# Feed-forward tile loop: fixed slots for the high weight halves, and a later place for the S4 split and the gated product

A Trainium2 kernel in Tile, reviewed for correctness before it was run.

## The reference

~~~python
import jax, jax.numpy as jnp
from jax import lax
import numpy as np
D_MODEL = 1024
BATCH = 1
SEQ = 512
DEPTH = 2
CHUNK = 64
N_A_LAYERS = DEPTH // 2
N_B_LAYERS = DEPTH - N_A_LAYERS
HEAD_DIM = 64
N_MIX_HEADS = (3 * D_MODEL // 4) // HEAD_DIM
D_MIX = N_MIX_HEADS * HEAD_DIM
N_MEM_HEADS = 4
D_MEMQ = D_MODEL - D_MIX
N_MEM = 256
LORA_W = 64
LORA_A = 64
LORA_V = 32
LORA_G = 128
LN_X_EPS = 64e-5
RMS_EPS = 1e-6
LEFT_CHUNKS = 8
BAND = (LEFT_CHUNKS + 1) * CHUNK
PAD_LEN = LEFT_CHUNKS * CHUNK
REL_CLIP = 256
REL_TABLE = CHUNK + REL_CLIP
D_FF = 256 * ((8 * D_MODEL // 3 + 255) // 256)
CONV_W = 3
kernel_name = 'hybrid_rwkv7_chunkattn_yoco_mem'
def rms_norm(x, g):
    xf = x.astype(jnp.float32)
    y = xf * lax.rsqrt(jnp.mean(xf * xf, axis=-1, keepdims=True) + RMS_EPS)
    return (y * g.astype(jnp.float32)).astype(x.dtype)
def token_shift(x):
    return jnp.pad(x[:, :-1], ((0, 0), (1, 0), (0, 0)))
def wkv7_scan(r, w, k, v, a, b):
    bsz, _, nh, hd = r.shape
    xs = tuple(jnp.swapaxes(t, 0, 1) for t in (r, w, k, v, a, b))
    def step(state, inp):
        r_t, w_t, k_t, v_t, a_t, b_t = inp
        sa = jnp.einsum('bhvk,bhk->bhv', state, a_t)
        state = (state * w_t[:, :, None, :] + sa[..., None] * b_t[:, :, None, :]
                 + v_t[..., None] * k_t[:, :, None, :])
        return state, jnp.einsum('bhvk,bhk->bhv', state, r_t)
    s0 = jnp.zeros((bsz, nh, hd, hd), jnp.float32)
    _, ys = lax.scan(step, s0, xs)
    return jnp.swapaxes(ys, 0, 1)
def rwkv7_time_mix(h, p_rkv, mu_rkv, mu_x, w0, w1, w2, a0, a1, a2, g1, g2,
                   k_k, k_a, r_k, lnx_w, lnx_b, v_first, v_res):
    bsz, seq, _ = h.shape
    f32 = jnp.float32
    dh = token_shift(h) - h
    xw = h + dh * mu_x[0]
    xa = h + dh * mu_x[1]
    xg = h + dh * mu_x[2]
    p_r, p_k, p_v = jnp.split(p_rkv, 3, axis=-1)
    r = p_r + (token_shift(p_r) - p_r) * mu_rkv[0]
    k = p_k + (token_shift(p_k) - p_k) * mu_rkv[1]
    v = p_v + (token_shift(p_v) - p_v) * mu_rkv[2]
    if v_res is None:
        v_first = v
    else:
        mu_v, v0, v1, v2 = v_res
        xv = h + dh * mu_v
        v = v + (v_first - v) * jax.nn.sigmoid(v0 + (xv @ v1) @ v2)
    w_log = (-jax.nn.softplus(-(w0 + jnp.tanh(xw @ w1) @ w2)) - 0.5).astype(f32)
    decay = jnp.exp(-jnp.exp(w_log))
    a = jax.nn.sigmoid(a0 + (xa @ a1) @ a2).astype(f32)
    g = jax.nn.sigmoid(xg @ g1) @ g2
    def heads(t):
        return t.astype(f32).reshape(bsz, seq, N_MIX_HEADS, HEAD_DIM)
    def per_head(p):
        return p.astype(f32).reshape(N_MIX_HEADS, HEAD_DIM)
    r_h, k_h, v_h, w_h, a_h = heads(r), heads(k), heads(v), heads(decay), heads(a)
    kk = k_h * per_head(k_k)
    kk = kk / jnp.maximum(jnp.sqrt(jnp.sum(kk * kk, axis=-1, keepdims=True)), 1e-12)
    k_h = k_h * (1.0 + (a_h - 1.0) * per_head(k_a))
    y = wkv7_scan(r_h, w_h, k_h, v_h, -kk, kk * a_h)
    mean = jnp.mean(y, axis=-1, keepdims=True)
    var = jnp.mean(jnp.square(y - mean), axis=-1, keepdims=True)
    y = (y - mean) * lax.rsqrt(var + LN_X_EPS) * per_head(lnx_w) + per_head(lnx_b)
    y = y + jnp.sum(r_h * k_h * r_k.astype(f32), axis=-1, keepdims=True) * v_h
    out = y.reshape(bsz, seq, D_MIX).astype(h.dtype) * g
    return out, v_first
def rel_bias_band(table):
    i = jnp.arange(CHUNK)[:, None]
    j = jnp.arange(BAND)[None, :]
    dist = i + PAD_LEN - j
    idx = jnp.clip(dist, -(CHUNK - 1), REL_CLIP) + (CHUNK - 1)
    return table[:, idx].astype(jnp.float32)
def chunk_attention(q, k_pad, v_pad, bias):
    bsz, nh, seq, hd = q.shape
    n_chunks = seq // CHUNK
    scale = HEAD_DIM ** -0.5
    neg = jnp.finfo(jnp.float32).min
    def one_chunk(c):
        start = c * CHUNK
        qc = lax.dynamic_slice_in_dim(q, start, CHUNK, axis=2)
        kc = lax.dynamic_slice_in_dim(k_pad, start, BAND, axis=2)
        vc = lax.dynamic_slice_in_dim(v_pad, start, BAND, axis=2)
        s = jnp.einsum('bhqd,bhkd->bhqk', qc, kc).astype(jnp.float32) * scale + bias
        kpos = start - PAD_LEN + jnp.arange(BAND)
        s = jnp.where(kpos >= 0, s, neg)
        p = jax.nn.softmax(s, axis=-1).astype(vc.dtype)
        return jnp.einsum('bhqk,bhkd->bhqd', p, vc)
    o = lax.map(one_chunk, jnp.arange(n_chunks))
    return o.transpose(1, 0, 3, 2, 4).reshape(bsz, seq, nh * hd)
def memory_attention(q_mem, mem_n, w_mem_kv):
    bsz, seq, _ = q_mem.shape
    k_m, v_m = jnp.split(mem_n @ w_mem_kv, 2, axis=-1)
    q = q_mem.reshape(bsz, seq, N_MEM_HEADS, HEAD_DIM)
    k = k_m.reshape(bsz, -1, N_MEM_HEADS, HEAD_DIM)
    v = v_m.reshape(bsz, -1, N_MEM_HEADS, HEAD_DIM)
    s = jnp.einsum('bshd,bmhd->bhsm', q, k).astype(jnp.float32) * HEAD_DIM ** -0.5
    p = jax.nn.softmax(s, axis=-1).astype(v.dtype)
    return jnp.einsum('bhsm,bmhd->bshd', p, v).reshape(bsz, seq, D_MEMQ)
def conv_glu(h, w_in, conv_w, conv_b, w_out):
    seq = h.shape[1]
    gate, val = jnp.split(h @ w_in, 2, axis=-1)
    gp = jnp.pad(gate, ((0, 0), (CONV_W - 1, 0), (0, 0)))
    conv = conv_b + sum(conv_w[j] * gp[:, j:j + seq] for j in range(CONV_W))
    return (jax.nn.gelu(conv, approximate=False) * val) @ w_out
def setup_inputs(seed: int = 0) -> dict:
    key = jax.random.key(seed)
    ks = iter(jax.random.split(key, 48))
    f32 = jnp.float32
    D = D_MODEL
    NA, NB = N_A_LAYERS, N_B_LAYERS
    NV = max(NA - 1, 0)
    def nrm(shape, scale):
        return jax.random.normal(next(ks), shape, f32) * scale
    def gain(shape):
        return 1.0 + nrm(shape, 0.02)
    def unif(shape):
        return jax.random.uniform(next(ks), shape, f32)
    n = jnp.arange(D_MIX, dtype=f32) / (D_MIX - 1)
    w0_base = -6.5 + 5.0 * n ** 0.85
    return {
        'x': nrm((BATCH, SEQ, D), 1.0),
        'mem': nrm((BATCH, N_MEM, D), 1.0),
        'mem_norm': gain((D,)),
        'ln1': gain((DEPTH, D)),
        'ln2': gain((DEPTH, D)),
        'w_out': nrm((DEPTH, D, D), D ** -0.5),
        'w_mem_kv': nrm((DEPTH, D, 2 * D_MEMQ), D ** -0.5),
        'ffn_in': nrm((DEPTH, D, 2 * D_FF), D ** -0.5),
        'ffn_conv': nrm((DEPTH, CONV_W, D_FF), CONV_W ** -0.5),
        'ffn_conv_b': nrm((DEPTH, D_FF), 0.02),
        'ffn_out': nrm((DEPTH, D_FF, D), D_FF ** -0.5),
        'a_w_in': nrm((NA, D, 3 * D_MIX + D_MEMQ), D ** -0.5),
        'a_mu_rkv': unif((NA, 3, D_MIX)),
        'a_mu_x': unif((NA, 3, D)),
        'a_w0': w0_base[None, :] + nrm((NA, D_MIX), 0.1),
        'a_w1': nrm((NA, D, LORA_W), D ** -0.5),
        'a_w2': nrm((NA, LORA_W, D_MIX), 0.1 * LORA_W ** -0.5),
        'a_a0': nrm((NA, D_MIX), 0.1),
        'a_a1': nrm((NA, D, LORA_A), D ** -0.5),
        'a_a2': nrm((NA, LORA_A, D_MIX), 0.1 * LORA_A ** -0.5),
        'a_g1': nrm((NA, D, LORA_G), D ** -0.5),
        'a_g2': nrm((NA, LORA_G, D_MIX), LORA_G ** -0.5),
        'a_k_k': 0.85 + nrm((NA, D_MIX), 0.02),
        'a_k_a': gain((NA, D_MIX)),
        'a_r_k': nrm((NA, N_MIX_HEADS, HEAD_DIM), 0.1),
        'a_lnx_w': gain((NA, D_MIX)),
        'a_lnx_b': nrm((NA, D_MIX), 0.02),
        'a_mu_v': unif((NV, D)),
        'a_v0': 1.0 + nrm((NV, D_MIX), 0.1),
        'a_v1': nrm((NV, D, LORA_V), D ** -0.5),
        'a_v2': nrm((NV, LORA_V, D_MIX), 0.1 * LORA_V ** -0.5),
        'ln_kv': gain((D,)),
        'w_kv': nrm((D, 2 * D_MIX), D ** -0.5),
        'b_w_in': nrm((NB, D, D_MIX + D_MEMQ), D ** -0.5),
        'b_rel': nrm((NB, N_MIX_HEADS, REL_TABLE), 0.2),
        'ln_f': gain((D,)),
    }
def reference(x, mem, mem_norm, ln1, ln2, w_out, w_mem_kv, ffn_in, ffn_conv, ffn_conv_b,
              ffn_out, a_w_in, a_mu_rkv, a_mu_x, a_w0, a_w1, a_w2, a_a0, a_a1, a_a2,
              a_g1, a_g2, a_k_k, a_k_a, a_r_k, a_lnx_w, a_lnx_b, a_mu_v, a_v0, a_v1, a_v2,
              ln_kv, w_kv, b_w_in, b_rel, ln_f):
    bsz, seq, _ = x.shape
    mem_n = rms_norm(mem, mem_norm)
    v_first = None
    k_pad = v_pad = None
    for layer in range(DEPTH):
        if layer < N_A_LAYERS:
            i = layer
            h = rms_norm(x, ln1[layer])
            p = h @ a_w_in[i]
            v_res = None if i == 0 else (a_mu_v[i - 1], a_v0[i - 1], a_v1[i - 1], a_v2[i - 1])
            mix, v_first = rwkv7_time_mix(
                h, p[..., :3 * D_MIX], a_mu_rkv[i], a_mu_x[i], a_w0[i], a_w1[i], a_w2[i],
                a_a0[i], a_a1[i], a_a2[i], a_g1[i], a_g2[i], a_k_k[i], a_k_a[i], a_r_k[i],
                a_lnx_w[i], a_lnx_b[i], v_first, v_res)
            q_mem = p[..., 3 * D_MIX:]
        else:
            j = layer - N_A_LAYERS
            if j == 0:
                k_s, v_s = jnp.split(rms_norm(x, ln_kv) @ w_kv, 2, axis=-1)
                def to_band(t):
                    t = t.reshape(bsz, seq, N_MIX_HEADS, HEAD_DIM).transpose(0, 2, 1, 3)
                    return jnp.pad(t, ((0, 0), (0, 0), (PAD_LEN, 0), (0, 0)))
                k_pad, v_pad = to_band(k_s), to_band(v_s)
            h = rms_norm(x, ln1[layer])
            p = h @ b_w_in[j]
            q = p[..., :D_MIX].reshape(bsz, seq, N_MIX_HEADS, HEAD_DIM).transpose(0, 2, 1, 3)
            mix = chunk_attention(q, k_pad, v_pad, rel_bias_band(b_rel[j]))
            q_mem = p[..., D_MIX:]
        mo = memory_attention(q_mem, mem_n, w_mem_kv[layer])
        x = x + jnp.concatenate([mix, mo], axis=-1) @ w_out[layer]
        x = x + conv_glu(rms_norm(x, ln2[layer]), ffn_in[layer], ffn_conv[layer],
                         ffn_conv_b[layer], ffn_out[layer])
    return rms_norm(x, ln_f)
_drawn_inputs = setup_inputs
def setup_inputs(seed=0):
    import zlib
    import numpy as np
    out = dict(_drawn_inputs(seed))
    spreads = {}
    factors = {'mem_norm': 8.0,
     'ln1': 3.005,
     'ln2': 2.725,
     'ffn_conv_b': 3.866,
     'a_w1': 8.0,
     'a_w2': 8.0,
     'a_k_k': 25.558,
     'a_k_a': 5.244,
     'a_lnx_w': 5.522,
     'a_lnx_b': 13.948,
     'ln_kv': 8.0,
     'b_rel': 3.491,
     'ln_f': 8.642}
    for name, (base, spread) in spreads.items():
        noise = np.random.default_rng([zlib.crc32(name.encode()), seed]).standard_normal(out[name].shape)
        drawn = base * np.exp(spread * noise) if base else spread * noise
        out[name] = __import__('jax').numpy.asarray(drawn.astype(out[name].dtype))
    for name, factor in factors.items():
        out[name] = (out[name] * factor).astype(out[name].dtype)
    return out
~~~

## The kernel before

This version passed the check below.

Parts that the change does not touch are left out, as marked.

~~~python
import math
from contextlib import ExitStack
import numpy as np
import concourse.bass as bass
import concourse.tile as tile
from concourse import mybir
from concourse._compat import with_exitstack
F32 = mybir.dt.float32
F32R = mybir.dt.float32r
AF = mybir.ActivationFunctionType
ALU = mybir.AluOpType
AX = mybir.AxisListType
I32 = mybir.dt.int32
PSUM = bass.MemoryType.PSUM
P = 128
S = 512
KD = 8
NPAIR = 6
NFF = 22
NMEM = 256
NCH = 8
RMS_EPS = 1e-6
LN_X_EPS = 64e-5
WIDE_K, WIDE_Y = (2, 3), (1, 2)
RS_K = 0.7232077432987396
RS_B, RS_C = -0.653698263378653, 0.8934251408618696
RS_D, RS_E = -3.069160394934084, 2.756275598910502
_VEC = [
# ... lines 29 to 37 left out
VOFF = {}
# ... lines 39 to 42 left out
NVEC = _o
_CST = [("ident", 128), ("ones_d", 2), ("blk1", 128), ("blkc", 128), ("hs1", 2), ("hsm", 2),
        ("m1", 128), ("i64", 64), ("x0", 128)]
COFF = {}
# ... lines 47 to 50 left out
NCST = _o
# ... lines 52 to 73 left out
def weave(gens, tc=None):
    live = [[g[0], float(g[1]), 0.0, 0.0, g[2] if len(g) > 2 else 0, None] for g in gens]
    now = 0.0
    while live:
        free = [e for e in live if e[5] is None or e[5]()]
        ready = [e for e in free if e[3] <= now]
        if not ready:
# ... lines 81 to 89 left out
            continue
        if callable(y):
            e[5] = y
            continue
        cost, wait = y if isinstance(y, tuple) else (y, 0)
        now += cost
        e[2] += cost
        e[3] = now + wait
W_AT = {"whi0": 0, "whi1": 32, "whi2": 0, "wlo0": 32, "wlo1": 0, "wlo2": 32}
W_NARROW = 16
@with_exitstack
def trunk_kernel(ctx, tc, A, out):
    nc = tc.nc
    PE, V, SC, GP = nc.tensor, nc.vector, nc.scalar, nc.gpsimd
    cp = ctx.enter_context(tc.tile_pool(name="cp", bufs=1))
    wp = ctx.enter_context(tc.tile_pool(name="wp", bufs=3))
    dp = ctx.enter_context(tc.tile_pool(name="dp", bufs=1, space=bass.MemoryType.DRAM))
    turns, held = {"whi": 0, "wlo": 0}, set()
    def wtile(name, dt=F32R, tag=None, at=None):
        if name in turns:
            n = turns[name]
            while (name, n) in held:
                n = (n + 1) % 3
            turns[name] = (n + 1) % 3
            tag = f"{name}{n}"
            at = W_AT[tag] if at is None else at
        else:
            at = at or 0
        t = wp.tile([P, 1056], dt, name=name, tag=tag or name, bufs=1 if name in turns else 2)
        return t[:, at:at + 1024]
    banks = {}
    def open_banks(stack, **n):
        for k, b in n.items():
            banks[k] = stack.enter_context(tc.tile_pool(name="ps" + k, bufs=b, space=PSUM))
    open_banks(ctx, D=2)
    cst = cp.tile([P, NCST], F32, name="cst")
    vec = cp.tile([P, NVEC + 28], F32, name="vec")[:, :NVEC]
    r1h = cp.tile([P, KD, S], F32R, name="r1h", tag="r1h")
    r1l = cp.tile([P, KD, S], F32R, name="r1l", tag="r1l")
    acc = cp.tile([P, S], F32, name="acc")
    rho = cp.tile([P, S], F32, name="rho")
    rc = cp.tile([P, 12], F32, name="rc")[:, :4]
    def C(name, lo=0, n=None):
        o, w = COFF[name]
        return cst[:, o + lo:o + lo + (w if n is None else n)]
    def Vc(name, i):
        return vec[:, VOFF[name][0] + i:VOFF[name][0] + i + 1]
    def ps_d(shape=(P, S)):
        return banks["D"].tile(list(shape), F32, name="psd", tag="psd")
    def ps_s(shape=(P, S)):
        return banks["S"].tile(list(shape), F32, name="pss", tag="pss")
    def ps_l(shape=(P, S)):
        return banks["L"].tile(list(shape), F32, name="psl", tag="psl")
    def ps_f():
        return banks["F"].tile([P, S], F32, name="psf", tag="psf")
    def ups():
        return ps_s((P, 8, 64))
    def open_tmp(stack, n):
        banks["tmp"] = stack.enter_context(tc.tile_pool(name="ep", bufs=n))
    def tmp(dt=F32, shape=(P, S)):
        return banks["tmp"].tile(list(shape), dt, name="tmp", tag="tmp")
    lo_on = [0]
    raw_at = [None]
    def split_w(raw, n, src=None, pin=lambda i: i, first=False, hold=False):
        hi = wtile("whi")
        lo = wtile("wlo")
        high = lambda: pin(SC.copy(hi[:, :n], raw))
        def low():
            if src is not None:
                pin(SC.activation(lo[:, :n], raw, AF.Copy, scale=-1.0))
                GP.dma_start(lo[:, :n], src, accum_op=ALU.add)
            else:
                pin(V.tensor_tensor(lo[:, :n], raw, hi[:, :n], op=ALU.subtract))
        first, second = (low, high) if first else (high, low)
        first()
        if hold:
            return hi, lo, second
        second()
        return hi, lo
    def raw_w(src, n=1024):
        raw = wtile("wraw", F32)
        raw_at[0] = nc.sync.dma_start(raw[:, :n], src)
        return raw[:, :n]
    def load_w(src, n=1024, lo=None):
        return split_w(raw_w(src, n), n, src if (lo_on[0] if lo is None else lo) else None)
    def mm3(ps, wh, wl, ah, al, start, stop):
        PE.matmul(ps, wh, ah, start=start, stop=False)
# ... lines 177 to 179 left out
    KO = [0, 2, 4, 6, 1, 3, 5, 7]
# ... lines 181 to 183 left out
    def dense(ps, units, act, order=None, start=True, stop=True):
        ks = [(w, j, k) for w, kk in units for j, k in enumerate(kk)]
        if order is not None:
            ks = [next(q for q in ks if q[2] == k) for k in order]
        for n, ((wh, wl), j, k) in enumerate(ks):
            ah, al = act(k)
            PE.matmul(ps, wh[:, j * P:(j + 1) * P], ah, start=start and n == 0, stop=False)
            dense_at[0] = PE.matmul(ps, wh[:, j * P:(j + 1) * P], al, start=False, stop=False)
            yield 432
        for n, ((wh, wl), j, k) in enumerate(ks):
            dense_at[0] = PE.matmul(ps, wl[:, j * P:(j + 1) * P], act(k)[0], start=False,
                                    stop=stop and n == len(ks) - 1)
            if n % 2 or n == len(ks) - 1:
                yield 432 if n % 2 else 216
# ... lines 198 to 205 left out
    def rsqrt_small(pool, a, n, r=None):
        if r is None:
            r = pool.tile([P, 8], F32, name="rsq", tag="rsq")
        y, q, u = (pool.tile([P, 8], F32, name="rsq" + x, tag="rsq" + x) for x in "yqu")
# ... lines 210 to 218 left out
    def rsqrt_steps(pool, a, n):
        r = pool.tile([P, 8], F32, name="rsq", tag="rsq")
        q = pool.tile([P, 8], F32, name="rsq2", tag="rsq2")
# ... lines 222 to 227 left out
    def norm_tile(src, m, gain, h_, l_):
        if gain is not None and m == KD - 1:
            scaled_split(src, m, gain, h_, l_)
        sq = acc if m == 0 else tmp()
        SC.activation(sq[:], src, AF.Square)
        if m:
            V.tensor_tensor(acc[:], acc[:], sq[:], op=ALU.add)
        if gain is not None and m < KD - 1:
            scaled_split(src, m, gain, h_, l_)
    def scaled_split(src, m, gain, h_, l_):
# ... lines 238 to 240 left out
    na, nr = (cp.tile([P, 8], F32, name=n_) for n_ in ("na", "nr"))
    def norm_steps(acc_, rho_, n=4, rc_=None, tied=False, apart=False, into=(None, None), root=None):
# ... lines 243 to 248 left out
        a = into[0] or cp.tile([P, 8], F32, name="rha", tag="rha")
        V.tensor_scalar(a[:, :n], ps[:, 0:2 * n:2], RMS_EPS, None, op0=ALU.add)
        r = root(cp, a[:, :n], n) if root else rsqrt_small(cp, a[:, :n], n, into[1])
        if rc_ is not None:
            V.tensor_copy(rc_[:, :n], r[:, :n])
        yield n * 220, 4000
# ... lines 255 to 265 left out
    def mem_attention(l, score, cost, dst, pr_tile, pt_tile):
        prs, pts = {}, {}
        def rows(f, hh):
            st = cp.tile([P, 16], F32, name="mst", tag="mst", bufs=2)
# ... lines 270 to 334 left out
    def ffn(l, hp, U, T, new_x, xT, after=None, tokens=None):
        (Uh, Ul), (Th, Tl) = U, T
        gain = f"ln2_{l}"
        sp = hp.tile([P, 7, S], F32, name="sp", tag="sp")
        hid32 = {j: sp[:, j] for j in range(7)}
        XU = lambda o, h: [tuple(t[:, 2 * k + o, h * 256:h * 256 + 256] for t in (Uh, Ul)) for k in range(4)]
        XT = lambda i: [tuple(t[:, 2 * k + i // 2, i % 2 * 256:i % 2 * 256 + 256] for t in (Th, Tl)) for k in range(4)]
        def prod(ps, w, x, late=False):
            (wh, wl), o, *ol = w
            ol = ol[0] if ol else o
            for ks in ((0, 1, 2), (3,)) if late else (range(4),):
                for k in ks:
                    for n in range(2):
                        PE.matmul(ps, wh[:, o + k * P:o + k * P + P], x[k][n], start=k == n == 0, stop=False)
                for k in ks:
                    PE.matmul(ps, wl[:, ol + k * P:ol + k * P + P], x[k][0], start=False, stop=k == 3)
        pinned = [True]
        def keep(ins):
            return tc.keep_in_program_order(ins) if pinned[0] else ins
        h1, h2 = slice(0, 256), slice(256, 512)
        G1, S2, G2, V2, S3, S1, V1 = range(7)
        S4 = V1
        class Seven:
            def __init__(self, j):
                self.j = j
            def load(self):
                self.raw = hp.tile([P, 7, S], F32, name="raw", tag="raw", bufs=2)
                self.second = A["ffn_in"][l, self.j].rearrange("a p s -> p a s")[:, :, S:2 * S]
                nc.sync.dma_start(self.raw[:, G2:V2 + 1], self.second)
                for o, a in ((V1, 1), (G1, 0)):
                    nc.sync.dma_start(self.raw[:, o], A["ffn_in"][l, self.j, a][:, 0:S])
            def pair(self, o):
                return self.raw[:, o:o + 2].rearrange("p a s -> p (a s)")
            def rest_apart(self):
                self.lows = [tmp(F32R) for _ in range(2)]
                for n, low in enumerate(self.lows):
                    SC.activation(low[:], self.raw[:, G2 + n], AF.Copy, scale=-1.0)
                    GP.dma_start(low[:], self.second[:, n], accum_op=ALU.add)
            def rest(self):
                self.low = wtile("wlv", tag="wraw", at=W_NARROW)
                keep(SC.activation(self.low[:], self.pair(G2), AF.Copy, scale=-1.0))
                GP.dma_start(self.low[:].rearrange("p (a s) -> p a s", a=2), self.second, accum_op=ALU.add)
            def sums(self):
                raw = self.raw
                keep(V.tensor_tensor(raw[:, S3:S1 + 1], raw[:, G1:V2 + 1:3],
                                     raw[:, V1:V1 + 1].to_broadcast([P, 2, S]), op=ALU.add))
            def sum2(self):
                raw = self.raw
                keep(V.tensor_tensor(raw[:, S2], raw[:, S1], raw[:, G1], op=ALU.add))
            def sum4(self):
                raw = self.raw
                keep(V.tensor_tensor(raw[:, S4], raw[:, S2], raw[:, G2], op=ALU.add))
            def sum4_apart(self):
                keep(SC.copy(self.raw[:, S4], self.raw[:, S2]))
                GP.dma_start(self.raw[:, S4], self.second[:, 0], accum_op=ALU.add)
            def high(self, what, n=1024):
                hi = wtile("whi", at=W_NARROW)
                keep(SC.copy(hi[:, :n], self.pair(what) if n > S else self.raw[:, what]))
                return hi
            def lower(self, what, hi, n=1024):
                lo = wtile("wlo", at=W_NARROW)
                keep(V.tensor_tensor(lo[:, :n], self.pair(what) if n > S else self.raw[:, what], hi[:, :n], op=ALU.subtract))
                return hi, lo
            def end1(self):
                g, f4 = self.g, self.f4
                keep(V.tensor_tensor(g[:], g[:], f4[:], op=ALU.add))
            def endr(self):
                keep(V.tensor_tensor(self.g[:], self.g[:], rho[:], op=ALU.mult))
            def endt(self):
                keep(SC.activation(x32[self.j % 2][:, 7], self.g[:], AF.Copy, scale=Vc(f"cw0_{l}", self.j)))
            def end3b(self):
                keep(V.scalar_tensor_tensor(self.c[:, 2:S], self.g[:, 0:S - 2], Vc(f"cw0_{l}", self.j), self.c[:, 2:S],
                                            op0=ALU.mult, op1=ALU.add))
            def endd(self):
                GP.dma_start(self.c[:, 2:S], x32[self.j % 2][:, 7, 0:S - 2], accum_op=ALU.add)
# ... lines 410 to 414 left out
            def end4(self):
                keep(SC.activation(self.c[:], self.c[:], AF.Gelu))
            def end5(self):
                keep(V.tensor_tensor(hid32[self.j], self.v[:], self.c[:], op=ALU.mult))
            def frame(self, prev2, prev, nxt, norm=None, ending=None):
                first = prev is None
                if nxt:
                    nxt.load()
                f1, f2, f3, self.f4 = (ps_f() for _ in range(4))
                g = self.g = tmp()
                prod(f1[:, h1], (self.gs, 0), XU(0, 0))
                if first:
                    hv = self.hv
                    self.h31 = self.high(S3)
                else:
                    hv = self.high(G2)
                keep(SC.copy(g[:, h1], f1[:, h1]))
                if first:
                    prod(self.f4[:, h1], ((hv, self.lows[0]), 0), XU(1, 0), True)
                if norm and not first:
                    run(norm)
                w31 = self.lower(S3, self.h31)
                if prev:
                    prev.end1()
                    prev.endr()
                prod(f2[:, h1], (self.gs, S), XT(T2), first)
                if first:
                    w4 = self.lower(S4, self.high(S4, S), S)
                if nxt and prev:
                    prev.end2()
                    prev.endt()
                elif prev:
                    next(ending)
                    next(ending)
                keep(V.tensor_tensor(g[:, h2], g[:, h1], f2[:, h1], op=ALU.subtract))
                if nxt and prev:
                    prev.end3()
                    prev.endd()
                if nxt:
                    nxt.sums()
                    nxt.sum2()
                    nxt.rest()
                    nxt.sum4_apart()
                if nxt and prev2:
                    prev2.end4()
                    prev2.end5()
                c = self.c = tmp()
                prod(f1[:, h2], (w31, 0), XT(T3))
                keep(V.tensor_tensor(c[:, h1], f1[:, h2], g[:, h2], op=ALU.subtract))
                if first:
                    next(norm)
                prod(f3[:, h2], (w31, S), XT(T1))
                if nxt:
                    nxt.gs = nxt.lower(G1, nxt.high(G1))
                else:
                    next(ending)
                if first:
                    next(norm)
                else:
                    w4 = self.lower(S4, self.high(S4, S), S)
                v = self.v = tmp()
                prod(f3[:, h1], ((hv, self.lows[1]), S, 0) if first else ((hv, self.low), S), XT(T4))
                keep(V.tensor_tensor(v[:].rearrange("p (a s) -> p a s", a=2), c[:, h1].unsqueeze(1).to_broadcast([P, 2, 256]),
                                     f3[:].rearrange("p (a s) -> p a s", a=2), op=ALU.add))
                keep(V.tensor_tensor(g[:, h2], g[:, h2], f3[:, h2], op=ALU.subtract))
                if nxt:
                    nxt.h31 = nxt.high(S3)
                else:
                    next(ending)
                if not first:
                    prod(self.f4[:, h1], ((hv, self.low), 0), XU(1, 0))
                prod(self.f4[:, h2], (w4, 0), XU(1, 1))
            def after_gate(self):
                self.end4()
                self.end5()
        def ending():
            j = NFF - 1
            last7 = made[j - 1]
            src = A["ffn_in"][l, j]
            made[j - 2].end2()
            wg = split_w(raw_w(src[0]), 1024, src[0], keep, True, True)
            yield
            wg[2]()
            made[j - 2].end3()
            made[j - 2].end3b()
            yield
            made[j - 3].end4()
            made[j - 3].end5()
            made[j - 2].end4()
            yield
# ... lines 505 to 510 left out
            last7.endr()
            made[j - 2].end5()
            wv = split_w(wv_raw, 1024, None, keep, hold=True)
            last7.end2()
# ... lines 515 to 524 left out
            tile21.end2()
            last7.end5()
            tile21.end3()
            tile21.end3b()
            tile21.end4()
            tile21.end5()
            yield
        BLOCK = {"g1": 0, "v1": 1, "g2": 2, "v2": 3}
# ... lines 533 to 549 left out
        def chunk(raw, c, spare=False):
            n = 2 if c < 3 else 1
            s_ = raw[:, 2 * c:2 * c + n].rearrange("p k s -> p (k s)")
            if spare and c > 1:
                hi, lo = (t[:, 2 * c - 4:2 * c - 4 + n].rearrange("p k s -> p (k s)") for t in (Th, Tl))
            else:
                hi = wtile("whi")[:, :n * S]
                lo = wtile("wlo")[:, :n * S]
            SC.copy(hi, s_)
            V.tensor_tensor(lo, s_, hi, op=ALU.subtract)
            return hi, lo, n
        def rows(pss, act, k0, ch, first, last):
            hi, lo, n = ch
            for t, ps in pss:
                ts = slice(t * P, t * P + P)
                for i in range(n):
                    for a in act:
                        PE.matmul(ps[:], a[:, k0 + i, ts], hi[:, i * S:i * S + S],
                                  start=bool(first) and (first is True or t in first) and a is act[0] and i == 0, stop=False)
            for t, ps in pss:
                ts = slice(t * P, t * P + P)
                for i in range(n):
                    PE.matmul(ps[:], act[0][:, k0 + i, ts], lo[:, i * S:i * S + S], start=False, stop=bool(last) and t in last and i == n - 1)
        def seventh(pss, raw, act, first=True, last=True, read=None, side=()):
            pss, side = list(enumerate(pss)), iter(side)
            if read is None:
                for c in range(4):
                    rows(pss, act, 2 * c, chunk(raw, c), first and c == 0, (0, 1) if last and c == 3 else ())
                    next(side, id)(0)
                return
            chs = [chunk(raw, c, True) for c in range(4)]
            for p in pss:
                for c in range(4):
                    rows([p], act, 2 * c, chs[c], first and c == 0, (0, 1) if c == 3 else ())
                    next(side, id)(0)
                read(p[0])
        def plain(pss, half, cs, new, ends=(), order=(0, 1, 2, 3), side=(), at=None):
            side = iter(side)
            for c in cs:
                raw = raw_w(A["ffn_outp"][l, half, c])
                if at is not None:
                    at.append(raw_at[0])
                rows([(t, pss[t]) for t in order], (Th, Tl), 2 * c, (*split_w(raw, 1024), 2),
                     c == 0 and new, c == 3 and ends)
                next(side, id)(0)
        def out_by_seven():
            raw, rs = (hp.tile([P, 7, S], F32, name="raw", tag="raw", bufs=2) for _ in range(2))
# ... lines 597 to 602 left out
            def scaled(th, t, mh, src=None):
                o = blk(th, t, mh)
                SC.activation(o, o if src is None else src, AF.Copy, scale=sc(th, t))
            def closed(th, t, mh, ps):
                o = blk(th, t, mh)
                V.scalar_tensor_tensor(o, ps[:], sc(th, t), o, op0=ALU.mult, op1=ALU.add)
            pa, pb = ([ps_f() for _ in two] for _ in two)
            at = []
            plain(pa + pb, 0, range(3), (0, 1, 2, 3), at=at)
            with tc.issue_after(at[1].ins):
                fetch(raw, "g1")
            with tc.issue_after(at[2].ins):
                fetch(rs, "v1", "v2")
            two_parts(operand(Uh), hd(x0, h1))
# ... lines 617 to 632 left out
            plain(pa + pb, 0, (3,), (), ())
            seventh(pa, raw, operand(Uh), first=False)
            fetch(raw, "g1", "v1")
            for t in two:
# ... lines 637 to 656 left out
            for t in two:
# ... lines 658 to 660 left out
                scaled(0, t, 1)
            seventh(pb, rs, operand(Ul), first=False)
            fetch(rs, "v2")
            for t in two:
                closed(1, t, 0, pb[t])
            sl = hp.tile([P, 7, S], F32R, name="sl", tag="raw", bufs=2)
# ... lines 667 to 680 left out
            def read(t):
# ... lines 682 to 684 left out
                else:
                    if t:
                        after.meanwhile()
                    after.turn(0, 1, blk, (t,))
            seventh(pe, rs, operand(sl), first=False, read=read,
                    side=() if tokens else [id, after.load, *side(1, 1), lambda _: after.post((4, 5, 6, 7), h2)])
            if not tokens:
# ... lines 692 to 695 left out
        for m in range(KD):
            yield
            x2[m % 2] = x_ = tmp()
            if m == 6:
                made[0].gs = made[0].lower(G1, made[0].high(G1))
            if m == 3:
                made[0].rest_apart()
            if m == 7:
                made[0].hv = made[0].high(G2)
            if m < KD - 1:
                norm_tile(xT[:, m], m, gain, Uh, Ul)
# ... lines 707 to 746 left out
    HS = (top, bot)
# ... lines 748 to 750 left out
    lp = actx.enter_context(tc.tile_pool(name="lp", bufs=1))
    kmT0 = lp.tile([P, 2, NMEM], F32, name="kmT0")
    vm0 = lp.tile([P, 2, 256], F32, name="vm0")
    vm = {0: vm0}
    kv1 = dp.tile([2, P, 2, 256], F32, name="kv1", tag="kv1")
    gsh = lp.tile([P, S], F32R, name="gsh")
    gsl = lp.tile([P, S], F32R, name="gsl")
    zw = lp.tile([P, S], F32R, name="zw")
    E = lp.tile([P, NCH, 65], F32, name="E")
    Tt3 = lp.tile([P, 3, NCH, 64], F32, name="Tt3")
    Tts = [Tt3[:, n_] for n_ in range(3)]
    om = lp.tile([P, 18], F32, name="om")
    blk1 = lp.tile([P, P], F32R, name="blk1")
    zs = lp.tile([P, S], F32R, name="zs")
    kneg = lp.tile([P, 6], F32, name="kneg")
    oka, kah = (lp.tile([P, 6], F32, name=n_) for n_ in ("oka", "kah"))
    aw0h = lp.tile([P, 12], F32, name="aw0h")
    Xs = [lp.tile([P, 8, 16], F32, name="Xs" + "ab"[n_]) for n_ in range(2)]
    kp = actx.enter_context(tc.tile_pool(name="kp", bufs=1))
    def kt_(name, shape=(P, S), bufs=None, dt=F32):
        if bufs is None:
            return kp.tile(list(shape), dt, name=name, tag=name)
        return kp.tile(list(shape), dt, name=name, tag=name, bufs=bufs)
# ... lines 774 to 777 left out
    def lora_load(idx):
        raw = wtile("wraw", F32)
        nc.sync.dma_start(raw[:], A["lora"][idx])
        return raw
# ... lines 782 to 784 left out
    xs += [flat(kt_("AR", (P, NCH, 2, 64), bufs=2), 2) for _ in range(2)]
    lraw = wtile("wraw", F32)
    for m in range(KD):
        nc.sync.dma_start(xs[m // 2][:, m % 2], A["xT"][:, m])
# ... lines 789 to 791 left out
    nc.sync.dma_start(vec[:, 24:], A["vec"][:, 24:])
    kraw = wtile("wraw", F32)
    nc.sync.dma_start(kraw[:], A["wA"][1])
    nc.sync.dma_start(cst, A["cst"])
# ... lines 796 to 806 left out
    mrc = lp.tile([P, 4], F32, name="mrc")
    def lora_split(idx, raw, parts=1):
        hi, lo = zip(*((wtile("whi"), wtile("wlo"))
                       for _ in range(2)))
        held.update((n_, (turns[n_] + 1 + i_) % 3) for n_ in turns for i_ in range(2))
        mraw = flat(kt_("KB", (P, NCH, 3, 64), bufs=2), 1)[:, 0, 0:1024]
        r3 = raw[:].rearrange("p (k f) -> p k f", k=8)
        m3 = mraw.rearrange("p (k f) -> p k f", k=8)
        n = 8 // parts
        for k in range(0, 8, n):
            s = slice(k * P, (k + n) * P)
            SC.copy(hi[0][:, s], raw[:, s])
            yield
            for nm, f0, f1 in ([("mux_w", 0, 64), ("mux_a", 64, 128)] if idx == 0 else [("mux_g", 0, 128)]):
                o = VOFF[nm][0] + k
                V.tensor_tensor(m3[:, k:k + n, f0:f1], r3[:, k:k + n, f0:f1],
                                vec[:, o:o + n].unsqueeze(2).to_broadcast([P, n, f1 - f0]), op=ALU.mult)
            SC.copy(hi[1][:, s], mraw[:, s])
            yield
        V.tensor_tensor(lo[0][:], raw[:], hi[0][:], op=ALU.subtract)
        V.tensor_tensor(lo[1][:], mraw, hi[1][:], op=ALU.subtract)
        yield list(zip(hi, lo))
    ls = lora_split(0, lraw, 2)
    for m in range(KD):
# ... lines 831 to 907 left out
    MEMKV_COST = 2 * (16 * 648 + 8 * 650) + 600
# ... lines 909 to 926 left out
    rsc = lp.tile([P, 3], F32, name="rsc")
    for n_, v_ in enumerate((RS_B / 2, RS_D / 2, LN_X_EPS)):
        GP.memset(rsc[:, n_:n_ + 1], v_)
    def head_wide(src, fix, bank, tied=False):
        sq, hi, lo = tmp(), tmp(F32R), tmp(F32R)
        SC.activation(sq[:], src, AF.Square)
        split_to(hi[:], lo[:], sq[:])
        ps = bank()
        with behind_dense() if tied else ExitStack():
            PE.matmul(ps[:], blk1[:], hi[:], start=True, stop=False)
            PE.matmul(ps[:], blk1[:], lo[:], start=False, stop=True)
        a, y, sh = tmp(), tmp(), tmp()
# ... lines 939 to 948 left out
    U = [(c, h, HS[h], HS[1 - h]) for c in range(NCH) for h in range(2)]
    MC = 16 * 80
    d2s = [dp.tile([2, 8, 2, 4, NCH, 32], F32, name="d2" + "ab"[n_], tag="d2" + "ab"[n_]) for n_ in range(2)]
    def prepare(i, T):
        weight = lambda j: load_w(A["wA"][i * 3 + j], lo=i > 1 or (i == 1 and j == 2))
        if i:
            T["w"] = weight(1)
        wa = kt_("wa", (P, 2, P))
        for h in range(2):
            nc.sync.dma_start(wa[HS[h]], A["wa2"][i].rearrange("p (a f) -> p a f", a=2))
        wah = kt_("wah", (P, 2, P), dt=F32R)
        wal = kt_("wal", (P, 2, P), dt=F32R)
        split_to(wah[:], wal[:], wa[:])
        pz = ps_s()
# ... lines 963 to 972 left out
        SC.activation(th[:], pa[:], AF.Tanh, scale=0.5, bias=aw0h[:, i:i + 1])
        def proj(j, nm, nxt):
            w = T.pop("w")
            if nxt is not None:
                T["w"] = weight(nxt)
            ps = ps_d()
            yield from dense(ps[:], [(w, K8)], hact)
# ... lines 980 to 987 left out
        KB = kt_("KB", (P, NCH, 3, 64), bufs=2)
        AR = kt_("AR", (P, NCH, 2, 64), bufs=2)
# ... lines 990 to 1000 left out
        def keys():
# ... lines 1002 to 1025 left out
            d1 = dp.tile([2, 4, NCH, 16, 16], F32, name="d1", tag="d1", bufs=2)
# ... lines 1027 to 1084 left out
        n0 = 21 if i < NPAIR - 1 else 18
        at = {1: decay(), n0: kk, n0 + 3: kk, n0 + 6: kk, n0 + 8: bo}
        for n, y in enumerate(chain(proj(1, "k", 0), proj(0, "r", 2), proj(2, "v", None))):
            yield y
            if n + 1 in at:
                y = next(at[n + 1])
                if y:
                    yield y
# ... lines 1093 to 1096 left out
    PREP_COST = 24 * 648 + 860 + 700 + 430 + MC + 430
    def front(i, T, nxt=None):
        v, KB, AR, Tt, Lc, Tc = c3(T["v"][:]), T["KB"], T["AR"], T["Tt"], T["Lc"], T["Tc"]
        ML = kt_("ML", (P, 2, NCH, 192), bufs=2)
# ... lines 1101 to 1113 left out
        VT = kt_("VT", (P, 3, NCH, 64), bufs=2)
# ... lines 1115 to 1134 left out
        yield 800
        if nxt is not None:
            yield lambda: "scores" in nxt
        else:
            yield 0, 9000
        def tied():
            order = ExitStack()
            for ins in (dense_at[0],) if nxt is None else (nxt["keys"], *nxt["scores"]):
                order.enter_context(tc.issue_after(ins.ins))
            return order
        Tn = kt_("Tn", (P, NCH, 32))
        with tied():
            tn = V.transpose(Tn[:].rearrange("p c s -> p (c s)"), Tc[:].rearrange("p c s -> p (c s)"))
        if nxt is None:
            tc.keep_in_program_order(tn)
        ps = ps_s((P, 8, 16))
# ... lines 1151 to 1159 left out
        Y = kt_("Y", (P, NCH, 16))
        with tied():
            SC.copy(Y[:], ps[:])
            for u in range(4):
                rw = slice(u * 32, u * 32 + 32)
                tt = SC.copy(Tt[rw, :, u % 2 * 32:u % 2 * 32 + 32], Tc[rw])
                if nxt is None and u == 0:
                    tc.keep_in_program_order(tt)
        yield 200, 600
# ... lines 1169 to 1180 left out
    FRONT_COST = 2 * 1000 + 1000 + 3 * 800
    def own_tiles():
        return (kt_("W", (P, 8, 64)), kt_("MQ", (P, 8, 128)), kt_("X", (P, 8, 32)), kt_("Tl", (P, NCH, 32)),
                kt_("g2h", (P, P), dt=F32R), kt_("g2l", (P, P), dt=F32R), ps_l)
    def other_tiles():
        ar = kt_("AR", (P, NCH, 2, 64), bufs=2)[:].rearrange("p c s t -> p (c s t)")
        part = lambda o, n: ar[:, o:o + 8 * n].rearrange("p (c t) -> p c t", c=8)
        mq = kt_("KB", (P, NCH, 3, 64), bufs=2)[:].rearrange("p c s t -> p (c s t)")[:, 0:1024]
        mq = mq.rearrange("p (c t) -> p c t", c=8)
        g = kt_("Lr", (P, 2, P), dt=F32R)
        return part(0, 64), mq, part(512, 32), part(768, 32), g[:, 0], g[:, 1], ps_d
    def back(i, T, dst, tiles=own_tiles, go=None):
# ... lines 1193 to 1276 left out
        pr_ = next(hr)
        if go is not None:
            yield go
        pg = ps_l()
# ... lines 1281 to 1286 left out
    BACK_COST = 2 * 650 + 2 * MC + 4 * 1100 + 1700 + 6 * 150 + 7 * 150 + 700 + 1080
    mixd = dp.tile([4, P, S], F32, name="mixd", tag="mixd")
# ... lines 1289 to 1327 left out
    held.clear()
    first = prepare(0, Ts[0])
    for _ in range(5):
        next(first)
    memT = [flat(kt_("AR", (P, NCH, 2, 64), bufs=2), 4) for _ in range(2)]
    for u in range(2):
# ... lines 1334 to 1346 left out
    for d_ in d2s:
        nc.sync.dma_start(d_[:].rearrange("b m g u c i -> (b m g u) (c i)"), zero[:, 0:256])
    weave([(first, .981 * PREP_COST), (chain(lora_one(), mem_kv()), 16 * 648 + MEMKV_COST)])
    act1 = hact
    pre = []
# ... lines 1352 to 1371 left out
    def ahead():
        yield lambda: "mem" in over and "state" in Ts[NPAIR - 1]
        yield from out_ahead(0, act1, AHEAD, 2, pre)
    AHEAD = [0, 1, 2, 3, 4, 6, 7]
# ... lines 1376 to 1384 left out
    mid = ctx.enter_context(tc.tile_pool(name="mid", bufs=1))
    xT = mid.tile([P, KD, S], F32, name="xT")
    def new_r(i, r, dt):
        return (cp, mid)[r - 1].tile([P, KD, S], dt, name=f"r{r}" + "hl"[i], tag=f"r{r}" + "hl"[i])
# ... lines 1389 to 1395 left out
    hp = fctx.enter_context(tc.tile_pool(name="hpA", bufs=1))
    def new_t():
        return [hp.tile([P, KD, S], F32R, name="t" + u, tag="t" + u) for u in "hl"]
    class Back:
# ... lines 1400 to 1412 left out
        def load(self, _):
            self.first = [load_w(A["wB"][i]) for i in range(2)]
        def meanwhile(self):
            self.pq = [ps_d() for _ in range(2)]
            run(dense(self.pq[0][:], [(self.first[0], K8)], act2, order=K8[0:4], stop=False))
        def begin(self):
            self.kv = [new_r(i, 1, F32R) for i in range(2)]
# ... lines 1420 to 1431 left out
    back_ = Back()
    mixer = ffn(0, hp, (r2h, r2l), new_t(), lambda i, dt: new_r(i, 1, dt), xT, back_)
    with fctx:
        next(mixer)
# ... lines 1436 to 1439 left out
    with ExitStack() as bctx:
        open_banks(bctx, S=6)
        open_tmp(bctx, 4)
        bp = bctx.enter_context(tc.tile_pool(name="bp", bufs=1))
        ap_ = bctx.enter_context(tc.tile_pool(name="ap", bufs=2))
        mixb = dp.tile([KD, P, S], F32, name="mixb", tag="mixb")
        kmT1, vm1 = (bp.tile([P, 2, 256], F32, name=n_) for n_ in ("kmT1", "vm1"))
# ... lines 1447 to 1461 left out
        LAG = 3
        UNITS = [0, 1, "m0", "m1", 2, 3, 4, 5]
        def after_unit(i, n):
            at = UNITS.index(i) - n
            return lambda: at < 0 or UNITS[at] in done
        def q_proj(i, T, unit=None):
# ... lines 1468 to 1472 left out
        def q_split(ps, T):
            q = tmp()
            V.scalar_tensor_tensor(q[:], ps[:], 0.125, rho[:], op0=ALU.mult, op1=ALU.mult)
            qs = ap_.tile([P, 2, S], F32R, name="qs", tag="qs", bufs=3)
# ... lines 1477 to 1480 left out
        def k_proj(i, T, ps=None):
# ... lines 1482 to 1488 left out
            ks = ap_.tile([P, 2, S], F32R, name="ks", tag="ks")
            kl = ap_.tile([P, 2, S], F32R, name="kl", tag="kl")
# ... lines 1491 to 1497 left out
        def v_proj(g, wv=None):
            yield lambda: g < 2 or 2 * g - 3 in done
            vS[g] = ap_.tile([P, 4, 256], F32, name="vS", tag="vS")
# ... lines 1501 to 1514 left out
        def attention(i, T):
            yield lambda: "k" in T and i // 2 in vS
            qs, (ks, kl) = T["q"], T["k"]
            big = [ap_.tile([P, S], F32, name="big", tag="big", bufs=3) for hh in range(2)]
# ... lines 1519 to 1521 left out
            pts = [ap_.tile([P, 4, S], F32, name="ptT", tag="ptT", bufs=3) for hh in range(2)]
            sbs = {}
            def rows(hh, qt):
                n = (qt + 1) * P
                st = ap_.tile([P, 4], F32, name="st", tag="st", bufs=6)
# ... lines 1527 to 1531 left out
                sb = sbs[hh, qt] = ap_.tile([P, S], F32, name="sb", tag="sb", bufs=4)
# ... lines 1533 to 1563 left out
        ATT_COST = 2 * 1280 * 1.7 + 2300
# ... lines 1565 to 1582 left out
        def pt_tile(f, hh, kt):
            if f not in ptB:
                ptB[f] = ap_.tile([P, 4, S], F32, name="ptT", tag="ptT", bufs=3)
            return ptB[f][:, hh * 2 + kt]
        Tm = [{}, {}]
        def mem_qk(f):
            yield from q_proj(6 + f, Tm[f], f"m{f}")
            yield after_unit(f"m{f}", 2)
            ks = ap_.tile([P, 2, S], F32R, name="ks", tag="ks")
            kl = ap_.tile([P, 2, S], F32R, name="kl", tag="kl")
# ... lines 1593 to 1607 left out
        memB = mem_attention(1, score_b, 430, dst_memb,
                             lambda hh, q2: ap_.tile([P, S], F32, name="sb", tag="sb", bufs=4), pt_tile)
# ... lines 1610 to 1618 left out
    with ExitStack() as fctx:
        open_banks(fctx, S=2, F=4)
        open_tmp(fctx, 6)
        hp = fctx.enter_context(tc.tile_pool(name="hpB", bufs=1))
        class Tokens:
            def __init__(self):
                self.ss = cp.tile([P, 8], F32, name="ss")
# ... lines 1626 to 1643 left out
            def out(self, th, ts, blk):
# ... lines 1645 to 1648 left out
                a = cp.tile([P, 8], F32, name="fa", tag="fa")
# ... lines 1650 to 1670 left out
def layout(i):
    g = {k: np.asarray(v) for k, v in i.items()}
    A = {}
# ... lines 1674 to 1720 left out
def kernel(**inputs):
# ... lines 1722 to 1725 left out
    A = layout(inputs)
    nc = _bacc.Bacc("TRN2", target_bir_lowering=False, num_devices=1)
    arrays, aps = {}, {}
    for name, a in A.items():
        arrays[f"in_{name}_dram"] = a
        aps[name] = nc.dram_tensor(f"in_{name}_dram", a.shape, _mybir.dt.from_np(a.dtype), kind="ExternalInput").ap()
    out = nc.dram_tensor("out_0_dram", (S * KD * P,), F32, kind="ExternalOutput").ap()
# ... lines 1733 to 1738 left out
~~~

## The change

The change gives the high half of each gate weight (`G1`) its own `whi` slot, and lets the other high halves alternate between the two remaining slots. A `G2` copy then need not wait for the gate weight's last matmul. The first frame makes its S4 split at the same place as every other frame. The product `end5` of the tile two frames back moves behind the current tile's `f3` reads, so the Vector engine frees PSUM and feeds the matmuls sooner.

~~~diff
--- before.py
+++ after.py
@@ -104,11 +104,11 @@
     cp = ctx.enter_context(tc.tile_pool(name="cp", bufs=1))
     wp = ctx.enter_context(tc.tile_pool(name="wp", bufs=3))
     dp = ctx.enter_context(tc.tile_pool(name="dp", bufs=1, space=bass.MemoryType.DRAM))
     turns, held = {"whi": 0, "wlo": 0}, set()
-    def wtile(name, dt=F32R, tag=None, at=None):
+    def wtile(name, dt=F32R, tag=None, at=None, slot=None):
         if name in turns:
-            n = turns[name]
+            n = turns[name] if slot is None else slot
             while (name, n) in held:
                 n = (n + 1) % 3
             turns[name] = (n + 1) % 3
             tag = f"{name}{n}"
@@ -353,8 +353,9 @@
             return tc.keep_in_program_order(ins) if pinned[0] else ins
         h1, h2 = slice(0, 256), slice(256, 512)
         G1, S2, G2, V2, S3, S1, V1 = range(7)
         S4 = V1
+        other = [2]
         class Seven:
             def __init__(self, j):
                 self.j = j
             def load(self):
@@ -387,9 +388,13 @@
             def sum4_apart(self):
                 keep(SC.copy(self.raw[:, S4], self.raw[:, S2]))
                 GP.dma_start(self.raw[:, S4], self.second[:, 0], accum_op=ALU.add)
             def high(self, what, n=1024):
-                hi = wtile("whi", at=W_NARROW)
+                if what == G1:
+                    slot = 0
+                else:
+                    slot, other[0] = other[0], 3 - other[0]
+                hi = wtile("whi", at=W_NARROW, slot=slot)
                 keep(SC.copy(hi[:, :n], self.pair(what) if n > S else self.raw[:, what]))
                 return hi
             def lower(self, what, hi, n=1024):
                 lo = wtile("wlo", at=W_NARROW)
@@ -437,10 +442,8 @@
                 if prev:
                     prev.end1()
                     prev.endr()
                 prod(f2[:, h1], (self.gs, S), XT(T2), first)
-                if first:
-                    w4 = self.lower(S4, self.high(S4, S), S)
                 if nxt and prev:
                     prev.end2()
                     prev.endt()
                 elif prev:
@@ -456,9 +459,8 @@
                     nxt.rest()
                     nxt.sum4_apart()
                 if nxt and prev2:
                     prev2.end4()
-                    prev2.end5()
                 c = self.c = tmp()
                 prod(f1[:, h2], (w31, 0), XT(T3))
                 keep(V.tensor_tensor(c[:, h1], f1[:, h2], g[:, h2], op=ALU.subtract))
                 if first:
@@ -467,17 +469,18 @@
                 if nxt:
                     nxt.gs = nxt.lower(G1, nxt.high(G1))
                 else:
                     next(ending)
+                w4 = self.lower(S4, self.high(S4, S), S)
                 if first:
                     next(norm)
-                else:
-                    w4 = self.lower(S4, self.high(S4, S), S)
                 v = self.v = tmp()
                 prod(f3[:, h1], ((hv, self.lows[1]), S, 0) if first else ((hv, self.low), S), XT(T4))
                 keep(V.tensor_tensor(v[:].rearrange("p (a s) -> p a s", a=2), c[:, h1].unsqueeze(1).to_broadcast([P, 2, 256]),
                                      f3[:].rearrange("p (a s) -> p a s", a=2), op=ALU.add))
                 keep(V.tensor_tensor(g[:, h2], g[:, h2], f3[:, h2], op=ALU.subtract))
+                if nxt and prev2:
+                    prev2.end5()
                 if nxt:
                     nxt.h31 = nxt.high(S3)
                 else:
                     next(ending)
~~~

## The check

The check is the build for the chip, then a run in the instruction-level simulator with its race detector on. The run must end, and the outputs must be finite and agree with the reference within bounds. The ways it can end:

A. it passes
B. a data race: two accesses to the same memory (SBUF, PSUM or DRAM) that nothing orders, a PSUM bank conflict among them
C. a semaphore race: a wait that different increments can meet, or an increment or clear that is not ordered with a wait and can change what the wait sees
D. deadlock or hang: instructions wait on each other for ever, whether the build finds the cycle, the simulator stops, or the run times out
E. NaN or inf turns up in an output or on the way
F. wrong values: finite, but they differ from the reference by more than the check allows
G. a read of memory that was never written or still holds another tile's data, or an access out of bounds
H. the build refuses the kernel: no space, an operand or instruction that the hardware rules do not allow, or a check of the builder such as low-precision accumulation
I. the chip stops the program with an error

## The review, before the run

**Slots of `whi`.** `G1` takes slot 0. The other calls alternate 2, 1, 2, 1.
- Frame 0 gives hv=2, h31=1, S4=2 and next h31=1. The S4 copy reuses hv's slot while `prod(f3[:, h1], ((hv, self.lows[1]), S, 0) ...)` is still to come. That matmul does not need S4, so this is only a stall. The old rotation already had such waits (next `G1` on hv, `G2` on `gs`).
- Odd frames use hv=2, S4=1, h31=2. Even frames use 1, 2, 1. Each new tile waits only for reads that do not depend on it.
- Frame 20 is tighter. After hv=1, `turns["whi"]` is 2, so `wg` in `ending()` queues behind h31 in slot 2, and S4 then queues behind `wg`. S4 must wait for tile 21's gate matmuls, which appear to be traced later. That order is feasible if PE can run them before `prod(self.f4[:, h2], (w4, 0), ...)`. The lines that would settle it are left out, so this is a second suspicion.

**Slots of `wlo`.** The rotation becomes w31, gs, S4, each reusing a slot whose last read is already past. Safe.

**PSUM.** The four `ps_f` tiles per frame keep their order of first write. `v` and `g[:, h2]` still read `f3` before the next frame needs the bank. Safe.

**raw and S4.** S4 is read from `self.raw` within its own frame, before that `raw` buffer is loaded again. Safe.

**Values.** Operands and arithmetic are unchanged. `end5` still follows `end4` and reads the same `v` and `c`.

**The `tmp` pool deserves the least trust.** The second layer opens it with `open_tmp(fctx, 6)`. A frame takes three tiles: `g = self.g = tmp()`, `c = self.c = tmp()` and `v = self.v = tmp()`. The lifetimes are:
- `g_j` lives until the endings of frame j+1 (`end1`, `endr`, `end2`, `endt`, `end3`).
- `c_j` and `v_j` live until `keep(V.tensor_tensor(hid32[self.j], self.v[:], self.c[:], op=ALU.mult))`, which is `end5` in frame j+2.

Before the change, `prev2.end5()` ran ahead of `c = self.c = tmp()`. The peak was c and v of j-2, g, c and v of j-1, and `g_j`. That is exactly six, and `end5` freed two before `c_j` and `v_j` were written.

Now take frame 2, the first with `prev2`:
1. After `g2` is written, the live tiles are c0, v0, g1, c1, v1, g2, which is six.
2. The endings of tile 1 free g1, and c2 takes that slot. Live are c0, v0, c1, v1, g2, c2, again six.
3. `keep(V.tensor_tensor(v[:]...` is the first write of v2 and needs a seventh slot.

None of the six can be released there. c1 and v1 wait for frame 3. g2 is read by the following subtract and in frame 3. c2 is an input of the `v` instruction itself. c0 and v0 are released only by `prev2.end5()`.

`end5` now stands after the `v` write and after `keep(V.tensor_tensor(g[:, h2], g[:, h2], f3[:, h2], ...))`. All three are Vector instructions passed through `keep`, that is `tc.keep_in_program_order`, with `pinned = [True]`. The scheduler therefore may not pull `end5` forward.

So v2's write waits for a slot that `end5` frees, and `end5` waits behind v2's write. That is a cycle over slots, which the build finds. The visible endings allocate nothing, and the only hidden ones, `end2` and `end3`, fill five lines and could not remove a tile from this count. The first layer's pool size is not shown, but the second layer is enough.

Races and stale reads are unlikely, because Tile orders every reuse through releases. The only way out would be a weaker meaning of `keep_in_program_order`.

A 9%, B 1%, C 1%, D 84%, E 0.5%, F 1.5%, G 1%, H 1.5%, I 0.5%

Forecast: D

## The result

The version deadlocked.

~~~text
DeadlockException: Deadlock detected!
Tile tmp_5611 (needed by I-5624, InstTensorTensor from kernel.py::478) is waiting for a slot of tag 'tmp' (without tag= or offset=, a tile's tag is its name) of pool 'ep' (bufs=6); all of that tag's slots are held by tmp_5310, tmp_5362, tmp_5449, tmp_5483, tmp_5532, tmp_5577.
Tile psf_5659 (needed by I-5720, InstMatmult from kernel.py::348) is waiting for a slot of tag 'psf' (without tag= or offset=, a tile's tag is its name) of pool 'psF' (bufs=4); all of that tag's slots are held by psf_5530, psf_5531, psf_5657, psf_5658.
Tile raw_5782 (needed by I-5783, InstDMACopy from kernel.py::364) is waiting for a slot of tag 'raw' (without tag= or offset=, a tile's tag is its name) of pool 'hpA' (bufs=2); all of that tag's slots are held by raw_5524, raw_5653.
If the tiles on a line above must be live at the same time, raise bufs= for their tag or give some of them another tag.
  line 1736, in kernel: with _tile.TileContext(nc) as tc:
~~~

## The repair

A later version passed the same check. Against the failing version:

~~~diff
--- before.py
+++ after.py
@@ -425,18 +425,19 @@
                 first = prev is None
                 if nxt:
                     nxt.load()
                 f1, f2, f3, self.f4 = (ps_f() for _ in range(4))
                 g = self.g = tmp()
                 prod(f1[:, h1], (self.gs, 0), XU(0, 0))
                 if first:
                     hv = self.hv
                     self.h31 = self.high(S3)
+                    other[0] = 3 - other[0]
                 else:
                     hv = self.high(G2)
                 keep(SC.copy(g[:, h1], f1[:, h1]))
                 if first:
                     prod(self.f4[:, h1], ((hv, self.lows[0]), 0), XU(1, 0), True)
                 if norm and not first:
                     run(norm)
                 w31 = self.lower(S3, self.h31)
                 if prev:
@@ -454,39 +455,39 @@
                     prev.end3()
                     prev.endd()
                 if nxt:
                     nxt.sums()
                     nxt.sum2()
                     nxt.rest()
                     nxt.sum4_apart()
                 if nxt and prev2:
                     prev2.end4()
+                    prev2.end5()
                 c = self.c = tmp()
                 prod(f1[:, h2], (w31, 0), XT(T3))
                 keep(V.tensor_tensor(c[:, h1], f1[:, h2], g[:, h2], op=ALU.subtract))
                 if first:
                     next(norm)
                 prod(f3[:, h2], (w31, S), XT(T1))
                 if nxt:
-                    nxt.gs = nxt.lower(G1, nxt.high(G1))
+                    ghi = nxt.high(G1)
                 else:
                     next(ending)
                 w4 = self.lower(S4, self.high(S4, S), S)
                 if first:
                     next(norm)
                 v = self.v = tmp()
                 prod(f3[:, h1], ((hv, self.lows[1]), S, 0) if first else ((hv, self.low), S), XT(T4))
                 keep(V.tensor_tensor(v[:].rearrange("p (a s) -> p a s", a=2), c[:, h1].unsqueeze(1).to_broadcast([P, 2, 256]),
                                      f3[:].rearrange("p (a s) -> p a s", a=2), op=ALU.add))
                 keep(V.tensor_tensor(g[:, h2], g[:, h2], f3[:, h2], op=ALU.subtract))
-                if nxt and prev2:
-                    prev2.end5()
                 if nxt:
+                    nxt.gs = nxt.lower(G1, ghi)
                     nxt.h31 = nxt.high(S3)
                 else:
                     next(ending)
                 if not first:
                     prod(self.f4[:, h1], ((hv, self.low), 0), XU(1, 0))
                 prod(self.f4[:, h2], (w4, 0), XU(1, 1))
             def after_gate(self):
                 self.end4()
                 self.end5()
~~~

## Which parts matter

Each of these was run through the same check:

- only the part of the repair at lines 434 to 434 (from `else:`) of the failing version: deadlocked, as before
- only the part of the repair at lines 463 to 463 (from `c = self.c = tmp()`) of the failing version: deadlocked, as before
- the repair without its part at lines 434 to 434 (from `else:`) of the failing version: passed the check
- the repair without its part at lines 463 to 463 (from `c = self.c = tmp()`) of the failing version: read memory that it had not written, or went out of bounds ("RuntimeError: Attempt to read data for sbuf tensor sp_4950 (id: 568) accessed memory that's potentially conflicting with /   - Lc_3131 (line 776, id: 406) /   - kh_4030 (line 775, id: 507)")

## Why

**The fault.** The change moved `prev2.end5()` from before `c = self.c = tmp()` to after the two Vector writes that end the `f3` reads. `end5` is the last reader of two `tmp` tiles, the `c` and `v` of the tile two frames back. The pool `ep` has six slots for tag `tmp`.

**The count.** Call the stuck frame j. The message gives it as follows:
- The waiter is tmp_5611. Its first write is I-5624 at kernel.py line 478. Counting from the repair's hunk headers, where line 463 is `c = self.c = tmp()`, line 478 is `keep(V.tensor_tensor(v[:]...`. So tmp_5611 is `v` of frame j.
- A frame creates `g`, `c` and `v` in that order. The six holders, in creation order, fit `c` and `v` of j-2 (tmp_5310, tmp_5362), `c` and `v` of j-1 (tmp_5449, tmp_5483), and `g` and `c` of j (tmp_5532, tmp_5577). The `g` of j-1 is already gone.

**The cycle.** In code order the j-2 tiles come first, the write of `v` in frame j next, and `prev2.end5()` last. `v` needs a seventh slot.
- `c` and `v` of j-1 stay until the next frame.
- `g` of j is read by the following subtract and again in the next frame.
- `c` of j is an input of the waiting instruction.
- `c` and `v` of j-2 are released only by `end5`.

`end5` and the write of `v` are both Vector instructions passed through `keep`, so `end5` cannot move ahead. The write waits for `end5`, and `end5` stands behind the write.

In the earlier version `end5` came before `c`'s first write. The peak was then exactly six.

**The other two lines of the message are consequences.**
- After raw_5524 come three DMAs, four `psf` tiles (5528 to 5531) and tmp_5532. So psf_5530 and psf_5531 are `f3` and `f4` of frame j. By the same count psf_5659 is `f3` of the next frame. `f3` of j stays held because the blocked write reads it.
- raw_5782 is the load one frame later again. Its holders still have readers in frames that cannot proceed.

**The repair.** The cure is to put `prev2.end5()` back before `c = self.c = tmp()` and to delete the late call. It restores the release order and silences nothing. The runs bear on it so:
- Adding only the early call deadlocked as before. The late call was still there, so the j-2 tiles still had a reader behind `v`.
- The repair without the early call has no `end5` in the frame at all. It built, then read `sp` bytes that still belonged to other tiles, because most products were never written. Taking away the late reader is compatible with the cycle going, and the early call is what supplies the data.
- The line `other[0] = 3 - other[0]` deadlocked alone, and the repair passed without it. It has no part in the fault.

The `slot=` argument, the alternation through `other` and the single `w4` line remain in the passing version. No `whi` or `wlo` tile appears in the message.

**Not settled.** The repair also delays `nxt.lower(G1, ghi)`. No run deletes the late `end5` and leaves that line where it was. The line takes no `tmp` slot, so it plays no part in the count above; whether the kernel passes with it left in place is not run. Whether an unpinned `end5`, or a seventh `tmp` slot if memory allows one, would also build is not run.

## On a chip

No program reaches the chip, because the build stops on the cycle over slots. If one were emitted in this order, `v`'s write would wait for an instruction behind it in the Vector queue, which the Trainium skill's tensor engine page calls strict FIFO. That is an unsatisfiable wait, one of the causes of a hang listed in "Debugging Trainium Hangs"; no run above shows it on hardware.

## The review in hindsight

The review forecast D and named the cause. The step that decided it was listing the live `tmp` tiles at each first write in a frame: six before `v`, a seventh needed, and "c0 and v0 are released only by `prev2.end5()`". It then checked that the release goes through `keep` on the same engine, so the scheduler could not rescue the order. The tool's six holders and line 478 match that list tile for tile.

The report names pool `hpA`, so the build stuck in the first layer. The review counted on the second layer because only that pool's size was printed. The message shows six slots for the stuck layer's `ep` as well.

The second suspicion, `wg` queuing for `whi` slot 2 in frame 20, was rightly ranked lower and left open. The repair run without the `other[0]` flip keeps that slot order and passed, so it was not a fault there.

## What to carry to other kernels

When a change moves the last reader of a pooled tile later, list the live tiles of that tag at every first write between the old place and the new one, and compare the peak with `bufs`. If the reader and the blocked writer are pinned in program order, the scheduler cannot undo the move. When moving such a call back, delete the later copy too: the run with both calls still deadlocked, and the run with neither read bytes of `sp` that still belonged to other tiles.
